# Block with two FFNs, attention and a chunked delta-rule recurrence

A Trainium2 kernel in Tile, and a series of changes to it. Each change is traced through the code, then its result is given.

The kernel runs 264 tokens, 256 prefill and 8 decode, through a first FFN, a mixing stage with attention and a chunked recurrence, and a second FFN. `gemm` loads weights in chunks of up to four 128-column blocks, splits them into a high and a low part, and accumulates three products per block in a PSUM tile. In the mixing stage `win` produces one projection per tile number `t`, tiles 0 and 1 first and the others in the order of `SEQ`, while generators such as `prep` and `chain` are advanced by `tick` between chunks. `chain` carries a 64-column state per head through four chunks of 64 tokens, and `prep` also handles the eight decode batches. Tile orders the engines through the tiles' accesses and gives each tag a fixed number of slots.

## The inputs

The reference program's inputs, by name, type and shape:

~~~text
x_prompt: float32 [1, 256, 2048]
x_sample: float32 [8, 1, 2048]
cache_k: float32 [1, 8, 128, 4, 64]
cache_v: float32 [1, 8, 128, 4, 64]
state_wkv: float32 [1, 8, 16, 64, 64]
state_shift: float32 [1, 8, 3328]
rel_bias: float32 [32, 16]
ffn1_norm: float32 [1, 2048]
ffn1_w_gate: float32 [1, 2048, 5504]
ffn1_w_up: float32 [1, 2048, 5504]
ffn1_w_down: float32 [1, 5504, 2048]
mix_norm: float32 [1, 2048]
w_in: float32 [1, 2048, 4864]
attn_sinks: float32 [1, 16]
shift_mu: float32 [1, 3328]
decay_w0: float32 [1, 1024]
decay_w2: float32 [1, 64, 1024]
aaa_a0: float32 [1, 1024]
aaa_a2: float32 [1, 64, 1024]
gate_g2: float32 [1, 128, 1024]
key_k: float32 [1, 1024]
key_a: float32 [1, 1024]
bonus_r_k: float32 [1, 16, 64]
ln_x_w: float32 [1, 1024]
ln_x_b: float32 [1, 1024]
w_out: float32 [1, 2048, 2048]
ffn2_norm: float32 [1, 2048]
ffn2_w_gate: float32 [1, 2048, 5504]
ffn2_w_up: float32 [1, 2048, 5504]
ffn2_w_down: float32 [1, 5504, 2048]
final_norm: float32 [2048]
~~~

## The kernel

This version passes the check below. Parts that the changes do not touch are left out, as marked.

~~~python
import math
from contextlib import ExitStack, nullcontext
import numpy as np
import concourse.bass as bass
import concourse.tile as tile
from concourse import mybir
F32 = mybir.dt.float32
F32R = mybir.dt.float32r
AF = mybir.ActivationFunctionType
ALU = mybir.AluOpType
AX = mybir.AxisListType
P = 128
NP = 256
NB = 8
T = NP + NB
D = 2048
KD = 16
FF = 5504
NF = 43
NPAIR = 8
NSH = 26
NIN = 38
HALF = (slice(0, 64), slice(64, 128))
PARTS = [8, 7, 7, 7, 7, 7]
BATCH = [2, 2, 2, 2]
CH, NRAW, NHL = 4, 6, 4
NACC, NM = 3, 5
NH, NQ, NT, NLD = 16, 8, 16, 6
ROW = 320
NWARM = 11
NGM, NKR, NUV, NTT, NBT = 10, 5, 3, 2, 5
LAG = (8, 8, 5, 8)
P1 = (1, 3, 1, 1)
P2 = (2, 4, 1, 1)
TURN = 4
HOP = 3
NSTEP = 3
DWAIT = (11, 13, 13, 7)
PW = (2, 1, 3, 3, 9)
PZ = (2, 4, 2, 4)
PX = (1, 2, 1, 1)
DL = 2
XA = 3
ROWS = ((0, 96), (96, 96), (192, 72))
ALPHA = math.exp(-0.5)
LKV = 26
SEQ = [('b', 0), ('b', 1), ('b', 2), ('kv', 0), ('kv', 1), ('kv', 2), ('kv', 3), ('q', 0), ('q', 1), ('q', 2), ('q', 3), ('b', 3), ('q', 4), ('q', 5), ('q', 6), ('q', 7)]
PASS = [[0, 1, 2, 3], [8, 9, 10, 11, 12, 13, 14, 15], [4, 5, 6, 7]]
VG1, VGM, VG2, VGF = 0, 16, 32, 48
VMU, VKK, VKA, VA0, VRK, VLW, VLB, VSK, VSD = 64, 90, 98, 106, 114, 122, 130, 138, 154
NVEC = 155
CID, CBO, CCM, CMK = 0, 128, 256, 384
def body(tc, I, O):
    nc = tc.nc
    V, A, G, TE, SP = nc.vector, nc.scalar, nc.gpsimd, nc.tensor, nc.sync
    cnt = [0]
    big = [None]
    def uid(s):
        cnt[0] += 1
        return f"{s}{cnt[0]}"
    def tt(e, out, a, b, op):
        return e.tensor_tensor(out=out, in0=a, in1=b, op=op)
    def stt(out, a, s, b, op0, op1):
        return V.scalar_tensor_tensor(out=out, in0=a, scalar=s, in1=b, op0=op0, op1=op1)
    def ts(e, out, a, s1, op0, s2=None, op1=None):
        k = {} if op1 is None else dict(op1=op1)
        e.tensor_scalar(out=out, in0=a, scalar1=s1, scalar2=s2, op0=op0, **k)
    def act(out, in_, f, **k):
        return A.activation(out=out, in_=in_, func=f, **k)
    def bc(ap, shape):
        return ap.broadcast_to(list(shape))
    def mm(out, lhsT, rhs, start=True, stop=True, **k):
        return TE.matmul(out, lhsT, rhs, start=start, stop=stop, **k)
    def behind(i):
        tc.add_manual_dep(i.ins, big[0].ins.name, mybir.DependencyInfo(mybir.DependencyClass.NoSync, mybir.DependencyReason.SCHED_ONLY))
        return i
    tasks = []
    def tick(hold=()):
        for g in list(tasks):
            if g not in hold and next(g, tasks) is tasks:
                tasks.remove(g)
    def drain(only, hold=()):
        while any(g in only for g in tasks):
            tick(hold)
    def spawn(g):
        tasks.append(g)
        return g
    def pause(n):
        for _ in range(n):
            yield
    with ExitStack() as ctx:
        cp = ctx.enter_context(tc.tile_pool(name="cp", bufs=1))
        sp = ctx.enter_context(tc.tile_pool(name="sp", bufs=1))
        wp = ctx.enter_context(tc.tile_pool(name="wp", bufs=1))
        pp = ctx.enter_context(tc.tile_pool(name="pp", bufs=1, space=bass.MemoryType.PSUM))
        dp = ctx.enter_context(tc.tile_pool(name="dp", bufs=1, space=bass.MemoryType.DRAM))
        cur = [None]
        def blk(tag, n, dt=F32):
            t = sp.tile([P, n * ROW + (16 if tag == "e" else 0)], dt, tag=tag, bufs=1, name=uid(tag))
            return [t[:, j * ROW:j * ROW + T] for j in range(n)]
        def pairs(*rows):
            return [(t[j], t[j - 1]) for t in rows for j in range(len(t) - 1, 0, -2)]
        def tmp(shape=(P, T), dt=F32):
            pool, n = cur[0]
            return pool.tile(list(shape), dt, tag="t", bufs=n, name=uid("t"))
        def acc():
            return pp.tile([P, 512], F32, tag="acc", bufs=NACC, name=uid("acc"))
        def mp():
            return pp.tile([P, 512], F32, tag="m", bufs=NM, name=uid("m"))
        def chunk(src, n, e, ahead=True):
            w = n * P
            with tc.high_priority() if ahead else nullcontext():
                raw = wp.tile([P, CH * P], F32, tag="raw", bufs=NRAW, name=uid("raw"))
                hi = wp.tile([P, CH * P], F32R, tag="hi", bufs=NHL, name=uid("hi"))
                lo = wp.tile([P, CH * P], F32R, tag="lo", bufs=NHL, name=uid("lo"))
                SP.dma_start(raw[:, :w], src)
                A.copy(hi[:, :w], raw[:, :w])
                tt(e, lo[:, :w], raw[:, :w], hi[:, :w].bitcast(F32), ALU.subtract)
            return hi, lo
        def gemm(ps, src, xs, step=None, rng=None, ahead=True, ready=None):
            n = len(xs)
            for k0 in range(0, n, CH):
                k1 = min(n, k0 + CH)
                if rng and k0 not in rng:
                    continue
                hi, lo = ready or chunk(src[:, k0 * P:k1 * P], k1 - k0, V, ahead)
                for k in range(k0, k1):
                    xh, xl = xs[k]
                    c = slice((k - k0) * P, (k - k0 + 1) * P)
                    mm(ps[:, :T], hi[:, c], xh, k == 0, False)
                    mm(ps[:, :T], hi[:, c], xl, False, False)
                    big[0] = mm(ps[:, :T], lo[:, c], xh, False, k == n - 1)
                if step:
                    step()
        vec = cp.tile([P, NVEC], F32, name="vec")
        C = cp.tile([P, 512], F32, name="C")
        ss = cp.tile([P, NSH, NB], F32, name="ss")
        ones = cp.tile([P, P], F32, name="ones")
        G.memset(ones, 1.0)
        eps = cp.tile([P, 2], F32, name="eps")
        G.memset(eps[:, 0:1], 1e-5)
        G.memset(eps[:, 1:2], 64e-5)
        act(eps[:, 0:1], eps[:, 0:1], AF.Copy)
        warm = mp()
        for _ in range(NWARM):
            mm(warm[:, :P], ones, ones)
        def vc(i):
            return vec[:, i:i + 1]
        class Norm:
            def __init__(self, col, to=None, sq=None, most=2, gains=None):
                self.gains = vec[:, col:col + KD] if gains is None else gains
                self.most, self.xs, self.sums = most, [], [[], []]
                self.to, self.sq, self.free = to, sq, []
            def split(self, x, pin=False):
                k = len(self.xs)
                g = self.gains[:, k:k + 1]
                hi, lo = self.to[k]
                keep = tc.keep_in_program_order if pin else lambda i: i
                ins = keep(act(hi, x, AF.Copy, scale=g))
                keep(stt(lo, x, g, hi.bitcast(F32), ALU.mult, ALU.subtract))
                self.xs.append((hi, lo))
                return ins
# ... lines 163 to 177 left out
            def rstd(self, r):
                ps = mp()
                p = self.sums[0] + self.sums[1]
                for i, q in enumerate(p):
                    mm(ps[:, :T], ones, q, i == 0, i == len(p) - 1)
                act(r, ps[:, :T], AF.Sqrt, scale=1.0 / D, bias=eps[:, 0:1])
                V.reciprocal(r, r)
                return r
        def early(pi):
            keep = tc.keep_in_program_order
            if pi == 1:
                keep(A.dma_start(vec, I["vec"]))
                keep(A.dma_start(C, I["cst"]))
                keep(A.dma_start(ss, I["shs"]))
        copies = [(n, c, b) for n, c in (("ks", "ck"), ("vs", "cv")) for b in range(NB)]
        def copy_one():
            n, c, b = copies.pop()
            tc.keep_in_program_order(A.dma_start(O[n][b, 0:127, :], I[c][b, 1:128, :]))
        def hblock(nf):
            h = cur[0][0].tile([P, max(PARTS), 2, ROW], F32R, tag="h", bufs=2, name=uid("h"))
            return [(h[:, k, 1, :T], h[:, k, 0, :T]) for k in reversed(range(nf))]
        def ffn(nrm, xr, gu, dn, nxt, load, begin=None, side=None, ready=None, end=None):
            rstd = None
            f0 = 0
            for pi, nf in enumerate(PARTS):
# ... lines 203 to 227 left out
                for f in range(f0 + n0 if first else f0, f0 + nf):
                    pgu = [acc(), acc()]
                    if first and f == n0:
                        sq = iter(range(KD))
                        def step():
                            for k in [x for _, x in zip(range(2), sq)]:
                                nrm.square(xr[k], k % 2, True)
# ... lines 235 to 249 left out
                    for j, pg, pu in now:
                        E = V if last else G
# ... lines 252 to 257 left out
                        tt(E, u, u, s, ALU.mult)
                        hi, lo = hs[j - f0]
                        A.copy(hi, u)
                        tt(E, lo, u, hi.bitcast(F32), ALU.subtract)
                if pi == len(PARTS) - 1:
                    nrm.xs = None
                for o in range(KD):
                    ps = acc()
                    gemm(ps, dn[o, :, f0 * P:(f0 + nf) * P], hs)
                    if end and pi == len(PARTS) - 1 and o == KD - 1:
                        end(ps, xr[o])
                        continue
                    stt(xr[o], ps[:, :T], 0.5, xr[o], ALU.mult, ALU.add)
                    if pi == len(PARTS) - 1:
                        nxt(o)
                f0 += nf
        def first_ffn(n2):
            def load(k0):
                return n1.split(xr[k0], True)
            def nxt(o):
                n2.split(xr[o])
                n2.square(xr[o])
                A.dma_start(xsp[o], xr[o])
            with tc.tile_pool(name="f1", bufs=1) as fp:
                cur[0] = (fp, NH)
                x0 = fp.tile([P, KD + T], F32, name="x0")
                A.dma_start(x0, I["x0"])
                n1 = Norm(VG1, pairs(*xs4), ob, gains=x0[:, 0:KD])
                xr = [x0[:, KD:]]
                at = load(0)
                with tc.issue_after(at.ins):
                    first = chunk(I["gu1"][0, 0][:, 0:CH * P], CH, V, False)
                for e, j0, j1 in ((A, 1, 2), (SP, 2, 4)):
                    xg = fp.tile([P, j1 - j0, T], F32, name=uid("x"))
                    e.dma_start(xg, I["xT"][:, j0:j1, :])
                    xr += [xg[:, j] for j in range(j1 - j0)]
                def more(q):
                    xg = fp.tile([P, 4, T], F32, tag="x", bufs=3, name=uid("x"))
                    tc.keep_in_program_order(A.dma_start(xg, I["xT"][:, q * 4:q * 4 + 4, :]))
                    xr.extend(xg[:, j] for j in range(4))
                ffn(n1, xr, I["gu1"], I["dn1"], nxt, load, more, None, first)
        def dec_state(fp, XR):
            n = 4
            keep = tc.keep_in_program_order
            shp = (P, n, 64)
            def bj(i):
                return bc(XR[:, i:i + 1, :], shp)
            for k in range(64 // n):
                r = slice(k * n, k * n + n)
                S, t1, t2 = (fp.tile(list(shp), F32, tag="sd", bufs=9, name=uid("sd")) for _ in range(3))
                SP.dma_start(S, I["st"][:, r, :])
                yield
                keep(tt(V, t1, bc(XR[:, 3, r].unsqueeze(2), shp), bj(4), ALU.mult))
                keep(tt(V, S, S, bj(1), ALU.mult))
                keep(tt(V, t2, bc(XR[:, 0, r].unsqueeze(2), shp), bj(2), ALU.mult))
                keep(tt(V, S, S, t2, ALU.subtract))
                keep(tt(V, S, S, t1, ALU.add))
                yield
                SP.dma_start(O["wkvs"][:, r, :], S)
        def mixing(n2, n3, XD, XR):
            with tc.tile_pool(name="mx", bufs=1) as mx:
                cur[0] = (mx, NT)
                return mixing_body(mx, n2, n3, XD, XR)
        def mixing_body(mx, n2, n3, XD, XR):
            def fix(shape, name):
                return mx.tile(list(shape), F32, name=name)
            def ring(shape, tag, bufs):
                return mx.tile(list(shape), F32, tag=tag, bufs=bufs, name=uid(tag))
            def load(src, shape):
                t = ring(shape, "ld", NLD)
                SP.dma_start(t, src)
                return t
# ... lines 330 to 339 left out
            PJ = [fix((P, 268), f"pj{i}") for i in range(3)]
# ... lines 341 to 344 left out
            for i in range(4):
                G.tensor_copy(unit[i * 32:i * 32 + 32, :], ident[i * 32:i * 32 + 32, i * 32:i * 32 + 32])
            half = fix((P, 16), "half")
            ts(V, half, vec[:, VKA:VKA + 16], 0.5, ALU.mult)
            less = fix((P, 8), "less")
            ts(V, less, half[:, 0:8], -1.0, ALU.mult, 1.0, ALU.add)
            mu = vec[:, VMU:VMU + NSH]
            ts(V, nmu, mu, -1.0, ALU.mult, 1.0, ALU.add)
            tt(V, ss, ss, bc(mu.unsqueeze(2), (P, NSH, NB)), ALU.mult)
            qd = fix((P, 2, NB, 4), "qd")
            nbat = len(BATCH)
            scr = [dp.tile([BATCH[b] * 16, 1024], F32, tag=f"sa{b}", name=f"sa{b}") for b in range(nbat)]
            mixed = [None] * 16
            have = [False]
            def win(t):
                ps = acc()
                gemm(ps, I["win"][t], n2.xs, tick)
                if not have[0]:
                    n2.rstd(rs)
                    have[0] = True
                return ps
            def shifted(t, d):
                ps = win(t)
                pj = PJ[t % 3]
                with tc.high_priority():
                    tt(V, pj[:, 1:1 + T], ps[:, :T], rs, ALU.mult)
                G.tensor_copy(shc[:, t, :], pj[:, NP:NP + NB + 1])
                act(d[:, :NP], pj[:, 0:NP], AF.Copy, scale=vc(VMU + t))
                A.copy(d[:, NP:], ss[:, t, :])
                stt(d, pj[:, 1:1 + T], nmu[:, t:t + 1], d, ALU.mult, ALU.add)
                return d
            la, sgl = fix((P, T), "la"), fix((P, T), "sgl")
            class Batch:
                pass
            def c4(x):
                return x[:, :NP].rearrange("p (c t) -> p c t", c=4)
            def prep(p, bt, k, xrr, xk, xv):
                lw = load(I["lw"][p], (P, 256))
                zp = mp()
                mm(zp[:, :T], lw[0:65, 0:P], tw[0:65, :])
# ... lines 385 to 387 left out
                act(sg, zp[:, :T], AF.Tanh, scale=0.5)
                ts(G, sg, sg, 0.5, ALU.mult, 0.5, ALU.add)
                act(a, ap[:, :T], AF.Tanh, scale=0.5, bias=half[:, 8 + p:9 + p])
                kk, b = tmp(), tmp()
                act(kk, xk, AF.Copy, scale=vc(VKK + p))
                act(b, kk, AF.Square)
                yield from pause(PW[0])
                nps = mp()
                mm(nps[:, :T], bo, b)
                V.reciprocal(b, nps[:, :T])
                W, Wi = tmp((P, 4, 65)), tmp((P, 4, 64))
                V.tensor_tensor_scan(Wi.rearrange("p c t -> p (c t)"), keep, sg[:, :NP], 0.0, ALU.mult, ALU.add)
                G.memset(W[:, :, 0:1], 1.0)
                act(W[:, :, 1:65], Wi, AF.Exp, scale=-ALPHA)
                act(Wi, Wi, AF.Exp, scale=ALPHA)
                tc.keep_in_program_order(act(XD[:, 1, p, :], sg[:, NP:T], AF.Exp, scale=-ALPHA))
                G.tensor_copy(wc[:, p, :], W[:, :, 64])
                yield from pause(PW[1])
                rk = tmp((P, T + 2 * NB))
                stt(b, b, 1e24, kk, ALU.min, ALU.mult)
                stt(b, a, 1.0, b, ALU.add, ALU.mult)
                act(a, a, AF.Identity, scale=half[:, p:p + 1], bias=less[:, p:p + 1])
                kx = a
                tt(V, kx, a, xk, ALU.mult)
                stt(rk[:, :T], xrr, vc(VRK + p), kx, ALU.mult, ALU.mult)
                yield
                BK, KR = ring((P, 4, 3, 64), "bk", 2), ring((P, 3, 4, 64), "kr", NKR)
                bt.KR[k] = KR
                stt(KR[:, 0], c4(kk), -0.5, W[:, :, 0:64], ALU.mult, ALU.mult)
                tt(V, KR[:, 1], c4(xrr), W[:, :, 1:65], ALU.mult)
                s4 = (P, 4, 2, 64)
                tt(V, BK[:, :, 0:3:2, :], bc(c4(b).unsqueeze(2), s4), bc(Wi.unsqueeze(2), s4), ALU.mult)
                tt(V, BK[:, :, 1, :], c4(kx), Wi, ALU.mult)
                ts(G, XD[:, 6, p, :], kk[:, NP:T], 0.5, ALU.mult)
                for i, src in ((2, b), (3, xv), (4, kx), (5, xrr)):
                    G.tensor_copy(XD[:, i, p, :], src[:, NP:T])
                dq = rk[:, T:].rearrange("p (s b) -> p s b", s=2)
                tt(G, XD[:, 7, p, :], XD[:, 1, p, :], XD[:, 5, p, :], ALU.mult)
                tt(G, dq, XD[:, 2:5:2, p, :], bc(XD[:, 5:6, p, :], (P, 2, NB)), ALU.mult)
                vp = mp()
                for tb in range(2):
# ... lines 429 to 462 left out
                for tb in range(2):
                    TE.transpose(kp[:, tb * P:(tb + 1) * P], KR[:, 0, 2 * tb:2 * tb + 2, :], ident)
                for e in range(2):
                    for h in range(2):
                        A.copy(KR[HALF[h], 0, e:4:2, :],
                               kp[HALF[e], :256].rearrange("p (c t) -> p c t", c=2)[:, :, HALF[h]])
                bp = mp()
                for c in range(4):
                    TE.transpose(bp[:, c * P:(c + 1) * P], BK[:, c, 0:2, :], ident)
                bp = bp.rearrange("p (c t) -> p c t", c=4)
                BT = ring((P, 4, P), "BT", NBT)
                A.copy(BT[:, :, HALF[0]], bp[:, :, HALF[0]])
                for h in range(2):
                    A.copy(BT[HALF[h], :, HALF[1]], bp[HALF[1 - h], :, HALF[1]])
                bt.BT[k] = BT
                yield from pause(PX[1])
                gv, dps = mp(), mp()
                for i in range(NB):
                    c, g = i // 2, i % 2
                    for h in range(2):
                        r, o = HALF[h], HALF[1 - h]
                        mm(dps[r, 2 * i:2 * i + 2], st[i // 4][r, i % 4, :], XD[r, 6:8, p, i])
                        if h == g:
                            mm(gv[r, c * 64:c * 64 + 64], bt.Gm[k][h][o, c, 0:64], bt.UV[o, c, k, r])
                A.copy(KR[:, 2], gv[:, :256].rearrange("p (c t) -> p c t", c=4))
                dv = dps[:, 0:16].rearrange("p (b s) -> p s b", s=2)
                A.copy(XD[:, 0, p, :], dv[:, 0])
                tt(G, dq, dq, XD[:, 0:4:3, p, :], ALU.mult)
                tt(V, dq[:, 0], dv[:, 1], dq[:, 0], ALU.subtract)
                tt(G, XD[:, 7, p, :], dq[:, 0], dq[:, 1], ALU.add)
                yield
                bt.left -= 1
            def newbatch(i):
                bt = Batch()
                n = BATCH[i]
                bt.i, bt.n, bt.left, bt.p0, bt.near = i, n, n, sum(BATCH[:i]), 0
                bt.KR, bt.bv = [None] * n, [None] * n
                bt.Gm = [[None, None] for _ in range(n)]
                bt.BT = [None] * n
                bt.UV = ring((P, 4, n, P), "uv", NUV)
                return bt
            def chain(bt):
                n = bt.n
                while bt.left:
                    yield
                nr = n * 16
                ng = P // nr
                nj = 32 // ng
                X = ring((ng * nr, 32, 32), "X", 1)
                Y = ring((ng * nr, nj, 32), "Xt", 1)
# ... lines 513 to 516 left out
                TT = ring((P, n * 4, 64), "TT", NTT)
# ... lines 518 to 529 left out
                YT = X[:, 0:nj, :]
                V.transpose(YT, Y)
                W, PT = ring((P, n, 3, 64), "W", 1), ring((P, n, 3, 64), "PT", 1)
                TN = PT.rearrange("p k c t -> p (k c t)")[:, :n * 128].rearrange("p (m t) -> p m t", t=32)
# ... lines 534 to 562 left out
                N = ring((P, n, 4, 64), "N", 1)
# ... lines 564 to 572 left out
                v = wb[:, :n * 256].rearrange("p (k c t) -> p k c t", k=n, c=4)
                A.copy(W, v[:, :, 1:4, :])
                v = ub[:, :n * 256].rearrange("p (k c t) -> p c k t", k=n, c=4)
                for h in range(2):
                    (A.copy, V.tensor_copy)[h](uv[HALF[h], :, :, HALF[h]], v[HALF[1 - h]])
                yield from pause(P2[bt.i])
                pb, gb = mp(), mp()
                for k in range(n):
                    for c in range(1, 4):
                        x = (k * 3 + c - 1) * 64
                        for h in range(2):
                            r, o = HALF[h], HALF[1 - h]
                            mm(pb[o, x:x + 64], W[r, k, c - 1, :], bt.BT[k][r, c, r])
                            mm(gb[r, x:x + 64], W[r, k, c - 1, :], bt.Gm[k][h][r, c, 64:128])
                v = pb[:, :n * 192].rearrange("p (k c t) -> p k c t", k=n, c=3)
                for h in range(2):
                    r = HALF[h]
                    tt(V, PT[r], v[HALF[1 - h]], bc(ident[r, r].unsqueeze(1).unsqueeze(1), (64, n, 3, 64)), ALU.add)
                v = gb[:, :n * 192].rearrange("p (k c t) -> p k c t", k=n, c=3)
                for k in range(n):
                    tt(V, bt.KR[k][:, 1, 1:4, :], v[:, k], bt.KR[k][:, 1, 1:4, :], ALU.add)
                pN, pY = mp(), mp()
                for k in range(n):
                    for c in range(4):
                        x = (k * 4 + c) * 64
                        for h in range(2):
                            r = HALF[h]
                            mm(pN[r, x:x + 64], bt.BT[k][:, c, r], uv[:, c, k, r])
                for k in range(n):
                    for c in range(4):
                        x = (k * 4 + c) * 64
                        for h in range(2):
                            mm(pY[HALF[1 - h], x:x + 64], bt.Gm[k][h][:, c, 64:128], uv[:, c, k, HALF[h]],
                               k + c == 0, c == 0, skip_group_check=True)
                tt(V, N, pN[:, :n * 256].rearrange("p (k c t) -> p k c t", k=n, c=4),
                   bc(wc[:, bt.p0:bt.p0 + n, :].unsqueeze(3), (P, n, 4, 64)), ALU.mult)
                yield from pause(PX[3])
                S = N[:, :, 0, :]
                for c in range(1, 4):
                    ps = mp()
                    for k in range(n):
                        x = (k * 4 + c) * 64
                        for h in range(2):
                            r, o = HALF[h], HALF[1 - h]
                            mm(ps[r, k * 64:k * 64 + 64], PT[r, k, c - 1, :], S[r, k])
                            mm(pY[o, x:x + 64], bt.KR[k][r, 1, c, :], S[r, k], False, True, skip_group_check=True)
                    Sn = ring((P, n, 64), "S", 3)
                    for k in range(n):
                        stt(Sn[:, k], ps[:, k * 64:k * 64 + 64], wc[:, bt.p0 + k, c:c + 1], N[:, k, c, :], ALU.mult, ALU.add)
                    S = Sn
                    yield from pause(PX[2])
                for k in range(n):
                    A.dma_start(O["wkvp"][bt.p0 + k], S[:, k])
                g2s = [load(I["g2"][bt.p0 + k], (P, P)) for k in range(n)]
                yield from gnorm(bt, pY, N, g2s)
                if len(bts) == nbat and bt is bts[-1]:
                    spawn(turned())
                yield
            def turned():
                yield from pause(TURN)
                ps, xt = mp(), mp()
                for i in range(5):
                    TE.transpose((ps, xt)[i > 3][0:64, i % 4 * P:i % 4 * P + P], XD[:, i, :, :], ident)
                yield
                for h in range(2):
                    A.copy(XR[HALF[h], 0:4], ps[0:64].rearrange("p (c t) -> p c t", c=4)[:, :, HALF[h]])
                    A.copy(XR[HALF[h], 4], xt[0:64, HALF[h]])
                yield
            def gnorm(bt, pY, N, g2s):
# ... lines 642 to 682 left out
            kvn = [None] * 2
            def kvtask(w, p, xs):
                for h in range(2):
                    r = HALF[h]
                    A.dma_start(O[("kp", "vp")[w]][p, r], xs[h % len(xs)][r, P:NP])
                    G.tensor_copy(dkv[r, w, p, :], xs[h % len(xs)][r, NP:T])
                yield
                x = xs[0]
                tp = mp()
                TE.transpose(tp[0:8, 256:384], dkv[:, w, p, :], ident)
                if w:
                    for tb in range(2):
                        TE.transpose(tp[:, tb * P:(tb + 1) * P], x[:, tb * P:(tb + 1) * P], ident)
                    Vt[p] = kvb[4 + p][:, :256].rearrange("p (c t) -> p c t", c=2)
                    A.copy(Vt[p], tp[:, :256].rearrange("p (c t) -> p c t", c=2))
                if p == 0:
                    kvn[w] = tmp((8, 256))
                A.copy(kvn[w][:, p * P:(p + 1) * P], tp[0:8, 256:384])
                if p:
                    A.dma_start(O[("ks", "vs")[w]][:, 127, :], kvn[w])
# ... lines 703 to 779 left out
            def dec_attend(att, scores):
# ... lines 781 to 819 left out
                for b in range(NB):
                    for p in range(2):
                        c0 = p * 32 + b * 4
                        for h in range(2):
                            mm(ov[HALF[h], h, c0:c0 + 4], cvs[0][:, p * P:(p + 1) * P][:, HALF[h]], pv[:, h, c0:c0 + 4])
                    cvs.pop(0)
                    if b + 2 < NB:
                        cvs.append(load(I["cv"][b + 2], (P, 256)))
                    if b % 2:
                        yield
                of = od.rearrange("p a b i -> p (a b i)")
                for h in range(2):
                    r = HALF[h]
                    tt(V, of[r], ov[r, h, :], of[r], ALU.add)
                odv[0] = od
            shifted(0, la)
            act(tw[0:64, :], la[0:64, :], AF.Tanh)
            shifted(1, sgl)
            act(sgl, sgl, AF.Tanh, scale=0.5)
            ts(G, sgl, sgl, 0.5, ALU.mult, 0.5, ALU.add)
            bat, att, bts, scores = [], [], [], []
            for kind, i in SEQ:
                if kind == "b":
                    bt = newbatch(i)
                    for k in range(BATCH[i]):
                        p = bt.p0 + k
                        x = [shifted(2 + 3 * p + j, tmp()) for j in range(3)]
                        spawn(prep(p, bt, k, *x))
                    bat.append(spawn(chain(bt)))
                    bts.append(bt)
                    if len(bat) == len(BATCH):
                        A.dma_start(O["sh"], shc)
                elif kind == "kv":
                    w, p = i // 2, i % 2
                    ps = win(LKV + i)
                    if w:
                        xs = (tmp(),)
                        with tc.high_priority():
                            tt(V, xs[0], ps[:, :T], rs, ALU.mult)
                    else:
                        xs = (kvb[p],)
                        kT[p] = xs[0]
                        with tc.high_priority():
                            tt(V, xs[0], ps[:, :T], rs, ALU.mult)
                    spawn(kvtask(w, p, xs))
                else:
                    ps = win(LKV + 4 + i)
                    q = ob[i]
                    with tc.high_priority():
                        stt(q, ps[:, :T], 0.125, rs, ALU.mult, ALU.mult)
                    att.append(spawn(attend(i, q)))
                    if i % 4 == 3:
                        scores.append(spawn(dec_scores(i // 4)))
                    if len(att) == 8:
                        att.append(spawn(dec_attend(list(att), scores)))
            n2.xs = None
            xr = blk("x1", 8) + blk("x0", 8)
            for o in range(XA):
                SP.dma_start(xr[o], xsp[o])
            def split(i, to):
                hi, lo = to
                n = T if i < 8 else NP
                A.copy(hi[:, :n], mixed[i][:, :n])
                tt((G, V)[i % 2], lo[:, :n], mixed[i][:, :n], hi[:, :n].bitcast(F32), ALU.subtract)
                mixed[i] = (hi, lo)
            def need(ks):
                return [g for i, g in enumerate(bat) if any(k // 2 == i for k in ks)] + (att[:8] if max(ks) > 7 else [])
            k0 = 0
            late = []
# ... lines 889 to 921 left out
        def second_ffn(n3, xr, XR):
            fin = Norm(VGF, most=3)
            def load(k):
                if k >= CH:
                    n3.split(xr[k], True)
            with tc.tile_pool(name="f2", bufs=1) as fp:
                cur[0] = (fp, NH)
                ys = [fp.tile([P, 4, T], F32, tag="y", bufs=4, name=uid("y")) for _ in range(4)]
                rt = fp.tile([P, 48], F32, name="rt")
                sq = fp.tile([P, NQ, T], F32, name="sq")
                n3.sq = fin.sq = [sq[:, j] for j in range(NQ)]
                def nxt(o):
                    fin.square(xr[o])
                    if o == 0:
                        act(rt[:, 7:8], fin.sums[0][0][:, 0:1], AF.Sqrt)
                    act(ys[o // 4][:, o % 4], xr[o], AF.Copy, scale=vc(VGF + o))
                def last(ps, x):
                    a, b = slice(0, 176), slice(176, T)
                    q = fin.free.pop(0)
                    u, w = fin.sums[0]
                    tt(G, w, w, u, ALU.add)
                    stt(x[:, a], ps[:, a], 0.5, x[:, a], ALU.mult, ALU.add)
                    stt(x[:, b], ps[:, b], 0.5, x[:, b], ALU.mult, ALU.add)
                    tt(V, q[:, b], x[:, b], x[:, b], ALU.mult)
                    act(q[:, a], x[:, a], AF.Square)
                    fin.sums[0] = [w, q]
                    act(ys[3][:, 3], x, AF.Copy, scale=vc(VGF + KD - 1))
# ... lines 949 to 956 left out
                def sums(i):
                    for j, (c, n) in enumerate(ROWS):
                        keep(mm(sm[0:n, j:j + 1], p[i][:, c:c + n], ones[:, 0:1], i + j == 0, i == 1, skip_group_check=True))
                def turns(k):
                    for _ in range(k):
                        j, o = todo.pop(0)
                        c, n = ROWS[j]
                        keep(TE.transpose(turn[j][0:n, o * P:o * P + P], ys[2][:, o, c:c + n], ident))
                def spread(to):
                    for j, (c, n) in enumerate(ROWS):
                        keep(TE.transpose(to[:, c:c + n], bc(rt[0:n, j:j + 1], (n, P)), ident[0:n, 0:n]))
# ... lines 968 to 973 left out
                yt = fp.tile([P, 3, 512], F32, name="yt")
# ... lines 975 to 978 left out
                turns(3)
                ends = [(rt[0:n, j:j + 1], turn[j][0:n, :], yt[0:n, j], O["yt"][c:c + n]) for j, (c, n) in enumerate(ROWS)]
                r, x, y, o = ends[0]
                act(y, x, AF.Copy, scale=r)
                SP.dma_start(o, y)
                r, x, y, o = ends[1]
                ts(V, y, x, r, ALU.mult)
                SP.dma_start(o, y)
                A.copy(rb, again[:, :T])
                r, x, y, o = ends[2]
                act(y, x, AF.Copy, scale=r)
                A.dma_start(o, y)
                for e, q, o, n, r in ((V, SP, 0, 1, rp[:, :T]), (V, A, 1, 3, rp[:, :T]), (G, SP, 4, 4, rb), (V, A, 12, 4, rp[:, :T])):
                    y = ys[o // 4][:, o % 4:o % 4 + n]
                    tt(e, y, y, bc(r.unsqueeze(1), (P, n, T)), ALU.mult)
                    d = min(o, 8)
                    q.dma_start(O["yT"][:, d:d + n, :], y)
        xsp = [dp.tile([P, T], F32, tag=f"xsp{o}", name=f"xsp{o}") for o in range(KD)]
        xs4 = [blk(f"x{i}", 8, F32R) for i in (3, 2, 1, 0)]
        kvb, ob, yb = blk("kv", 6), blk("o", 8), blk("y", 8)
        n2, n3 = Norm(VGM, pairs(*xs4), ob), Norm(VG2)
        first_ffn(n2)
        with tc.tile_pool(name="dx", bufs=1) as dx:
            XD = dx.tile([P, 8, NPAIR, NB], F32, name="XD")
            XR = dx.tile([P, 5, 64], F32, name="XR")
            second_ffn(n3, mixing(n2, n3, XD, XR), XR)
OUTS = dict(yT=(P, 12, T), yt=(T, 512), kp=(2, P, P), vp=(2, P, P), ks=(NB, P, 256), vs=(NB, P, 256),
            wkvp=(NPAIR, P, 64), wkvs=(P, 64, 64), sh=(P, NSH, NB + 1))
def _sources():
    att, o = 1536, []
    t = lambda s: np.arange(s, s + P)
    o += [t(att + 3072), t(att + 3200)]
    for p in range(8):
        o += [t(att + j * 1024 + p * P) for j in range(3)]
    o += [t(1024), t(1152), t(1280), t(1408)]
    for q in range(8):
        o.append(_qcols(q))
    return np.concatenate(o)
def _qcols(t):
    p, i = t // 4, t % 4
    return np.concatenate([np.arange(h * 64, h * 64 + 64) for h in (8 * p + i, 8 * p + 4 + i)])
def _buckets():
    n = np.arange(0, 129)
    large = 16 + (np.log(np.maximum(n, 1) / 16.0) / math.log(8.0) * 16).astype(np.int64)
    return np.where(n < 16, n, np.minimum(large, 31))
# ... lines 1024 to 1068 left out
def unlay(o):
    y = o["yT"].transpose(2, 1, 0).reshape(T, 12 * P)
    y = np.concatenate([y[:, :8 * P], o["yt"], y[:, 8 * P:]], 1)
    kv = lambda x: np.ascontiguousarray(x.reshape(2, 2, 64, P).transpose(3, 0, 1, 2)).reshape(1, 1, P, 4, 64)
    wp = o["wkvp"].reshape(16, 64, 64).transpose(0, 2, 1)[None, None]
    ws = o["wkvs"].reshape(2, 8, NB, 64, 64).transpose(2, 1, 0, 3, 4).reshape(1, NB, 16, 64, 64)
    sh = np.empty((9, NSH * P), np.float32)
    sh[:, _sources()[:NSH * P] - 1536] = o["sh"].transpose(2, 1, 0).reshape(9, NSH * P)
    c = np.ascontiguousarray
    return (c(y[None, :NP]), c(y[NP:, None]), kv(o["kp"]), kv(o["vp"]), c(wp), c(sh[None, None, 0]),
            c(o["ks"].reshape(1, NB, P, 4, 64)), c(o["vs"].reshape(1, NB, P, 4, 64)), c(ws), c(sh[None, 1:]))
def kernel(**inputs):
    import concourse.bacc as bacc
    from concourse.bass_utils import run_bass_kernel_spmd
    arrays = layout({k: np.asarray(v) for k, v in inputs.items()})
    nc = bacc.Bacc("TRN2", target_bir_lowering=False, num_devices=1, dynamic_dma_scratch_size=1024)
    I = {k: nc.dram_tensor("in_" + k, v.shape, mybir.dt.from_np(v.dtype), kind="ExternalInput").ap()
         for k, v in arrays.items()}
    O = {k: nc.dram_tensor("out_" + k, s, F32, kind="ExternalOutput").ap() for k, s in OUTS.items()}
    with tile.TileContext(nc, schedule_with_timeline_sim=True) as tc:
        body(tc, I, O)
    r = run_bass_kernel_spmd(nc, [{"in_" + k: v for k, v in arrays.items()}], core_ids=[0])
    return unlay({k: np.asarray(r.results[0]["out_" + k]) for k in OUTS})
~~~

## The check

Each version is built for the chip and then run in the instruction-level simulator with its race detector on. The run must end, and the outputs must be finite and agree with the reference within bounds. A version can fail by a data race (a PSUM bank conflict among them), a semaphore race, a deadlock, NaN or inf, wrong values, a read of memory that it has not written, or a refusal by the build. The simulator fills memory that was never written with NaN and refuses most reads of bytes that still belong to an earlier tile. Tile gives a tile its slot at its first write; tiles of one tag take their slots in the order in which the code first writes them, while other ready work may be reordered; a deadlock over slots is found when the kernel is built.

## Change 1, to the kernel above

~~~diff
--- before.py
+++ after.py
@@ -137,7 +137,8 @@
         ss = cp.tile([P, NSH, NB], F32, name="ss")
         ones = cp.tile([P, P], F32, name="ones")
         G.memset(ones, 1.0)
-        eps = cp.tile([P, 2], F32, name="eps")
+        eps = cp.tile([P, 3], F32, name="eps")
+        G.memset(eps[:, 2:3], -1.0)
         G.memset(eps[:, 0:1], 1e-5)
         G.memset(eps[:, 1:2], 64e-5)
         act(eps[:, 0:1], eps[:, 0:1], AF.Copy)
@@ -404,7 +405,7 @@
                 G.tensor_copy(wc[:, p, :], W[:, :, 64])
                 yield from pause(PW[1])
                 rk = tmp((P, T + 2 * NB))
-                stt(b, b, 1e24, kk, ALU.min, ALU.mult)
+                tt(V, b, b, kk, ALU.mult)
                 stt(b, a, 1.0, b, ALU.add, ALU.mult)
                 act(a, a, AF.Identity, scale=half[:, p:p + 1], bias=less[:, p:p + 1])
                 kx = a
@@ -586,8 +587,7 @@
                             mm(gb[r, x:x + 64], W[r, k, c - 1, :], bt.Gm[k][h][r, c, 64:128])
                 v = pb[:, :n * 192].rearrange("p (k c t) -> p k c t", k=n, c=3)
                 for h in range(2):
-                    r = HALF[h]
-                    tt(V, PT[r], v[HALF[1 - h]], bc(ident[r, r].unsqueeze(1).unsqueeze(1), (64, n, 3, 64)), ALU.add)
+                    A.copy(PT[HALF[h]], v[HALF[1 - h]])
                 v = gb[:, :n * 192].rearrange("p (k c t) -> p k c t", k=n, c=3)
                 for k in range(n):
                     tt(V, bt.KR[k][:, 1, 1:4, :], v[:, k], bt.KR[k][:, 1, 1:4, :], ALU.add)
@@ -616,9 +616,11 @@
                             r, o = HALF[h], HALF[1 - h]
                             mm(ps[r, k * 64:k * 64 + 64], PT[r, k, c - 1, :], S[r, k])
                             mm(pY[o, x:x + 64], bt.KR[k][r, 1, c, :], S[r, k], False, True, skip_group_check=True)
-                    Sn = ring((P, n, 64), "S", 3)
+                    Z, Sn = ring((P, n, 64), "Z", 2), ring((P, n, 64), "S", 3)
                     for k in range(n):
-                        stt(Sn[:, k], ps[:, k * 64:k * 64 + 64], wc[:, bt.p0 + k, c:c + 1], N[:, k, c, :], ALU.mult, ALU.add)
+                        stt(Z[:, k], S[:, k], wc[:, bt.p0 + k, c:c + 1], N[:, k, c, :], ALU.mult, ALU.add)
+                    for k in range(n):
+                        stt(Sn[:, k], ps[:, k * 64:k * 64 + 64], wc[:, bt.p0 + k, c:c + 1], Z[:, k], ALU.mult, ALU.add)
                     S = Sn
                     yield from pause(PX[2])
                 for k in range(n):
~~~

The change drops the 1e24 bound on the reciprocal in `prep`, adds an unused -1.0 column to `eps`, and moves the identity out of `PT` into a new tile `Z` that feeds `Sn`. Two things are to be checked: whether every element of `nps` is such that `b` stays finite without the bound, and whether `Z` plus the product with the bare `PT` equals the former `Sn`.

`nps` is written by `mm(nps[:, :T], bo, b)`, and `b` holds `AF.Square` of `kk` in all T = 264 columns: 256 prefill tokens and 8 decode tokens, with no padding column. The old `ALU.min` with 1e24 changed a value only where the sum lay below 1e-24, so where the channels summed were all under 1e-12. `xk` comes from `shifted`, which scales each projection by `rs`, the normalising reciprocal root from `n2.rstd(rs)`. For the check's inputs, sums of squares at that scale are far above 1e-24, so the reciprocal is finite and the bound returned it unchanged.

Call the copied product M. Formerly `PT` was M plus the identity, so `ps` was MᵀS + S and `Sn` was wc·MᵀS + wc·S + N. Now `ps` is MᵀS, `Z[:, k]` is wc·S + N, and the second `stt` adds wc·MᵀS with the same `wc[:, bt.p0 + k, c:c + 1]`. The sum is the same for c = 1, 2, 3. `A.copy(PT[HALF[h]], v[HALF[1 - h]])` runs for both halves, so all of `PT` is written.

Verdict: it passes the check.

Result: the version passed the check.

## Change 2, to the kernel above

~~~diff
--- before.py
+++ after.py
@@ -44,6 +44,7 @@
 ROWS = ((0, 96), (96, 96), (192, 72))
 ALPHA = math.exp(-0.5)
 LKV = 26
+AHEAD = range(3, 30)
 SEQ = [('b', 0), ('b', 1), ('b', 2), ('kv', 0), ('kv', 1), ('kv', 2), ('kv', 3), ('q', 0), ('q', 1), ('q', 2), ('q', 3), ('b', 3), ('q', 4), ('q', 5), ('q', 6), ('q', 7)]
 PASS = [[0, 1, 2, 3], [8, 9, 10, 11, 12, 13, 14, 15], [4, 5, 6, 7]]
 VG1, VGM, VG2, VGF = 0, 16, 32, 48
@@ -117,13 +118,13 @@
                 A.copy(hi[:, :w], raw[:, :w])
                 tt(e, lo[:, :w], raw[:, :w], hi[:, :w].bitcast(F32), ALU.subtract)
             return hi, lo
-        def gemm(ps, src, xs, step=None, rng=None, ahead=True, ready=None):
+        def gemm(ps, src, xs, step=None, rng=None, ahead=True, ready=None, kept=None):
             n = len(xs)
             for k0 in range(0, n, CH):
                 k1 = min(n, k0 + CH)
                 if rng and k0 not in rng:
                     continue
-                hi, lo = ready or chunk(src[:, k0 * P:k1 * P], k1 - k0, V, ahead)
+                hi, lo = kept if kept and k1 == n else ready or chunk(src[:, k0 * P:k1 * P], k1 - k0, V, ahead)
                 for k in range(k0, k1):
                     xh, xl = xs[k]
                     c = slice((k - k0) * P, (k - k0 + 1) * P)
@@ -271,6 +272,26 @@
                     if pi == len(PARTS) - 1:
                         nxt(o)
                 f0 += nf
+        def split_early(fp):
+            todo = [(I["win"][t][:, 12 * P:], [kept[t - AHEAD[0], :, e] for e in range(2)]) for t in AHEAD]
+            raw, parts = [], []
+            while todo or raw or parts:
+                if parts:
+                    to, both = parts.pop()
+                    for d, x in zip(to, both):
+                        SP.dma_start(d, x.bitcast(F32) if len(d.shape) == 2 else x.bitcast(F32).rearrange("p (k c) -> p k c", k=2))
+                if raw:
+                    to, x = raw.pop()
+                    hi, lo = (fp.tile([P, CH * P], F32R, tag=n, bufs=2, name=uid(n)) for n in ("eh", "el"))
+                    A.copy(hi, x)
+                    tt(V, lo, x, hi.bitcast(F32), ALU.subtract)
+                    parts.append((to, (hi, lo)))
+                if todo:
+                    src, to = todo.pop(0)
+                    x = fp.tile([P, CH * P], F32, tag="er", bufs=2, name=uid("er"))
+                    SP.dma_start(x, src)
+                    raw.append((to, x))
+                yield
         def first_ffn(n2):
             def load(k0):
                 return n1.split(xr[k0], True)
@@ -295,7 +316,9 @@
                     xg = fp.tile([P, 4, T], F32, tag="x", bufs=3, name=uid("x"))
                     tc.keep_in_program_order(A.dma_start(xg, I["xT"][:, q * 4:q * 4 + 4, :]))
                     xr.extend(xg[:, j] for j in range(4))
-                ffn(n1, xr, I["gu1"], I["dn1"], nxt, load, more, None, first)
+                side = split_early(fp)
+                ffn(n1, xr, I["gu1"], I["dn1"], nxt, load, more, side, first)
+                assert next(side, side) is side
         def dec_state(fp, XR):
             n = 4
             keep = tc.keep_in_program_order
@@ -356,9 +379,21 @@
             scr = [dp.tile([BATCH[b] * 16, 1024], F32, tag=f"sa{b}", name=f"sa{b}") for b in range(nbat)]
             mixed = [None] * 16
             have = [False]
+            early = {}
+            def fetch(t):
+                if t not in AHEAD:
+                    return
+                if not early:
+                    early[None] = sp.tile([P, 8 * ROW], F32, tag="o", bufs=1, name=uid("o"))
+                x = early[None][:, i % 2 * 8 * P:(i % 2 + 1) * 8 * P]
+                with tc.high_priority():
+                    SP.dma_start(x.rearrange("p (e c) -> p e c", e=2), kept[i])
+                early[AHEAD[i]] = [x[:, e * CH * P:(e + 1) * CH * P].bitcast(F32R) for e in range(2)]
             def win(t):
                 ps = acc()
-                gemm(ps, I["win"][t], n2.xs, tick)
+                if t + 1 == AHEAD[0] or t in AHEAD:
+                    fetch(AHEAD.index(t) + 1 if t in AHEAD else 0)
+                gemm(ps, I["win"][t], n2.xs, tick, kept=early.get(t))
                 if not have[0]:
                     n2.rstd(rs)
                     have[0] = True
@@ -838,6 +873,7 @@
             act(sgl, sgl, AF.Tanh, scale=0.5)
             ts(G, sgl, sgl, 0.5, ALU.mult, 0.5, ALU.add)
             bat, att, bts, scores = [], [], [], []
+            ob = None
             for kind, i in SEQ:
                 if kind == "b":
                     bt = newbatch(i)
@@ -864,6 +900,7 @@
                     spawn(kvtask(w, p, xs))
                 else:
                     ps = win(LKV + 4 + i)
+                    ob = ob or blk("o", 8)
                     q = ob[i]
                     with tc.high_priority():
                         stt(q, ps[:, :T], 0.125, rs, ALU.mult, ALU.mult)
@@ -993,6 +1030,7 @@
                     tt(e, y, y, bc(r.unsqueeze(1), (P, n, T)), ALU.mult)
                     d = min(o, 8)
                     q.dma_start(O["yT"][:, d:d + n, :], y)
+        kept = dp.tile([len(AHEAD), P, 2, CH * P], F32, tag="kept", name="kept")
         xsp = [dp.tile([P, T], F32, tag=f"xsp{o}", name=f"xsp{o}") for o in range(KD)]
         xs4 = [blk(f"x{i}", 8, F32R) for i in (3, 2, 1, 0)]
         kvb, ob, yb = blk("kv", 6), blk("o", 8), blk("y", 8)
~~~

The change splits the last weight chunk of some `win` tiles during the first FFN, stores the parts in `kept`, and adds `fetch` to bring them back through a tile of tag "o". Two things are to be checked: whether any entry of `early` that `win(t)` passes to `gemm` holds the weights of that `t`, and whether tag "o" can pass from the old `ob` through `early[None]` to `blk("o", 8)`.

`fetch` takes `t` but indexes with `i`, which is the `i` of `for kind, i in SEQ:`. `win(t)` passes it `AHEAD.index(t) + 1`, which is t − 2, so its body first runs in `win(5)`. It stores under `AHEAD[i]`, that is 3 + i: key 3 from `win(5)` on, key 4 from `win(8)`, key 5 from `win(14)`, key 6 from `win(29)`. Tiles 3 to 6 are finished by then, and no tile number recurs. `early.get(t)` is None in every `win(t)`, so `gemm` splits all four chunks from `I["win"][t]`; the fetched data has no reader.

Tag "o" has one slot. The old `ob` held the squares, last read through `n2.rstd(rs)` in `win(0)`; then `early[None]` takes the slot at its first DMA. `blk("o", 8)` is first written by the `stt` of q 0. `early[None]` is also written by six DMAs of batch 3, coded after q 3, but these read only `kept` and need nothing from a `q`. They complete while that `stt` waits, and the slot passes on.

Verdict: it passes the check.

Result: the version passed the check.

## Change 3, to the kernel above

~~~diff
--- before.py
+++ after.py
@@ -586,8 +586,7 @@
                             mm(gb[r, x:x + 64], W[r, k, c - 1, :], bt.Gm[k][h][r, c, 64:128])
                 v = pb[:, :n * 192].rearrange("p (k c t) -> p k c t", k=n, c=3)
                 for h in range(2):
-                    r = HALF[h]
-                    tt(V, PT[r], v[HALF[1 - h]], bc(ident[r, r].unsqueeze(1).unsqueeze(1), (64, n, 3, 64)), ALU.add)
+                    A.copy(PT[HALF[h]], v[HALF[1 - h]])
                 v = gb[:, :n * 192].rearrange("p (k c t) -> p k c t", k=n, c=3)
                 for k in range(n):
                     tt(V, bt.KR[k][:, 1, 1:4, :], v[:, k], bt.KR[k][:, 1, 1:4, :], ALU.add)
@@ -616,9 +615,11 @@
                             r, o = HALF[h], HALF[1 - h]
                             mm(ps[r, k * 64:k * 64 + 64], PT[r, k, c - 1, :], S[r, k])
                             mm(pY[o, x:x + 64], bt.KR[k][r, 1, c, :], S[r, k], False, True, skip_group_check=True)
-                    Sn = ring((P, n, 64), "S", 3)
+                    Z, Sn = ring((P, n, 64), "Z", 2), ring((P, n, 64), "S", 3)
+                    tt(G, Z, S, bc(wc[:, bt.p0:bt.p0 + n, c:c + 1], (P, n, 64)), ALU.mult)
+                    tt(G, Z, Z, N[:, :, c, :], ALU.add)
                     for k in range(n):
-                        stt(Sn[:, k], ps[:, k * 64:k * 64 + 64], wc[:, bt.p0 + k, c:c + 1], N[:, k, c, :], ALU.mult, ALU.add)
+                        stt(Sn[:, k], ps[:, k * 64:k * 64 + 64], wc[:, bt.p0 + k, c:c + 1], Z[:, k], ALU.mult, ALU.add)
                     S = Sn
                     yield from pause(PX[2])
                 for k in range(n):
~~~

The change copies `PT` without the identity and has GpSimd form `Z` from `S`, `wc` and `N`, which replaces `N` as the addend of `Sn`. Two things are to be checked: whether `Z` plus the scaled product with the bare `PT` equals the former `Sn` for each `c`, and whether the two slots of tag "Z" fit in `mx` and are reused only after their readers.

`ps` is the product of `PT` transposed and `S`. With M for the copied values, the old `PT` was M plus the identity, giving `Sn` = wc·(MᵀS + S) + N. Now `ps` is MᵀS. The first GpSimd step forms S·wc, with column `c` broadcast over 64 for each of the n = 2 pairs, and the second adds `N[:, :, c, :]`. The `stt` multiplies `ps` by `wc[:, bt.p0 + k, c:c + 1]`, the same factor, and adds `Z[:, k]`. The result is wc·MᵀS + wc·S + N for c = 1, 2, 3; at c = 1 `S` is `N[:, :, 0, :]`. All inputs of GpSimd lie in SBUF.

A `Z` tile has 2 × 64 floats, 512 bytes per partition, so the tag adds 1 KiB to `mx`, whose whole size the printed lines do not show. Each tile is taken, written by two steps and read by two `stt` with no `yield` between. A third `Z` therefore waits only for readers coded before its own first write, and Tile releases the slot after them. No wait for a "Z" slot points forward, so none of them closes a circle.

Verdict: it passes the check.

Result: the version passed the check.

## Change 4, on top of change 1

~~~diff
--- before.py
+++ after.py
@@ -395,7 +395,9 @@
                 yield from pause(PW[0])
                 nps = mp()
                 mm(nps[:, :T], bo, b)
-                V.reciprocal(b, nps[:, :T])
+                A.copy(b, nps[:, :T])
+                ts(G, b, b, 1e-24, ALU.max)
+                tt(G, b, b, bc(eps[:, 2:3], (P, T)), ALU.pow)
                 W, Wi = tmp((P, 4, 65)), tmp((P, 4, 64))
                 V.tensor_tensor_scan(Wi.rearrange("p c t -> p (c t)"), keep, sg[:, :NP], 0.0, ALU.mult, ALU.add)
                 G.memset(W[:, :, 0:1], 1.0)
@@ -617,8 +619,8 @@
                             mm(ps[r, k * 64:k * 64 + 64], PT[r, k, c - 1, :], S[r, k])
                             mm(pY[o, x:x + 64], bt.KR[k][r, 1, c, :], S[r, k], False, True, skip_group_check=True)
                     Z, Sn = ring((P, n, 64), "Z", 2), ring((P, n, 64), "S", 3)
-                    for k in range(n):
-                        stt(Z[:, k], S[:, k], wc[:, bt.p0 + k, c:c + 1], N[:, k, c, :], ALU.mult, ALU.add)
+                    tt(G, Z, S, bc(wc[:, bt.p0:bt.p0 + n, c:c + 1], (P, n, 64)), ALU.mult)
+                    tt(G, Z, Z, N[:, :, c, :], ALU.add)
                     for k in range(n):
                         stt(Sn[:, k], ps[:, k * 64:k * 64 + 64], wc[:, bt.p0 + k, c:c + 1], Z[:, k], ALU.mult, ALU.add)
                     S = Sn
~~~

The change replaces the reciprocal of `nps` by a ScalarE copy, a GpSimd max with 1e-24 and a GpSimd power, and moves the computation of `Z` to GpSimd. Two things are to be checked: whether the power with the broadcast `eps[:, 2:3]` yields a finite reciprocal in every element of `b`, and whether the broadcast of `wc` gives `Z` the same values per `k` and `c` as before.

`G.memset(eps[:, 2:3], -1.0)` fills the column that `bc(eps[:, 2:3], (P, T))` repeats over all 264 columns, so every element of `b` is raised to −1. The Trainium skill's page "PSUM — Partial Sum Buffer" says that GpSimd cannot access PSUM; here `A.copy(b, nps[:, :T])` first brings the sums into SBUF. That copy reads what `mm(nps[:, :T], bo, b)` wrote, so it overwrites the squares only after the matmul has consumed them. `ts(G, b, b, 1e-24, ALU.max)` makes every base at least 1e-24 and positive. The power is then a reciprocal of at most 1e24, finite even for a sum of zero.

`wc[:, bt.p0:bt.p0 + n, c:c + 1]` has the shape (P, 2, 1), and the broadcast repeats its last axis 64 times. For pair `k` that is `wc[:, bt.p0 + k, c]`, the per-partition scalar which the former `stt` used. The second step adds `N[:, :, c, :]`, whose plane `k` is the former addend. Tile orders the two GpSimd steps and the `stt` that reads `Z[:, k]`, so `Z` keeps its values.

Verdict: it passes the check.

Result: the version passed the check.

## Change 5, on top of change 4

~~~diff
--- before.py
+++ after.py
@@ -480,18 +480,25 @@
                 bt.BT[k] = BT
                 yield from pause(PX[1])
                 gv, dps = mp(), mp()
-                for i in range(NB):
-                    c, g = i // 2, i % 2
+                for c in range(6):
+                    for h in range(2):
+                        mm(dps[HALF[h], 2 * c:2 * c + 2], st[c // 4][HALF[h], c % 4, :], XD[HALF[h], 6:8, p, c])
                     for h in range(2):
                         r, o = HALF[h], HALF[1 - h]
-                        mm(dps[r, 2 * i:2 * i + 2], st[i // 4][r, i % 4, :], XD[r, 6:8, p, i])
-                        if h == g:
+                        if c < 4:
                             mm(gv[r, c * 64:c * 64 + 64], bt.Gm[k][h][o, c, 0:64], bt.UV[o, c, k, r])
+                        else:
+                            i = c + 2
+                            mm(dps[o, 2 * i:2 * i + 2], st[1][r, i % 4, :], XD[r, 6:8, p, i])
                 A.copy(KR[:, 2], gv[:, :256].rearrange("p (c t) -> p c t", c=4))
-                dv = dps[:, 0:16].rearrange("p (b s) -> p s b", s=2)
-                A.copy(XD[:, 0, p, :], dv[:, 0])
+                both = st[0][:, 0, 0:16]
+                A.copy(both, dps[:, 0:16])
+                dv = both.rearrange("p (b s) -> p s b", s=2)
+                G.tensor_copy(XD[:, 0:8:7, p, 0:6], dv[:, :, 0:6])
+                for h in range(2):
+                    G.tensor_copy(XD[HALF[h], 0:8:7, p, 6:8], dv[HALF[1 - h], :, 6:8])
                 tt(G, dq, dq, XD[:, 0:4:3, p, :], ALU.mult)
-                tt(V, dq[:, 0], dv[:, 1], dq[:, 0], ALU.subtract)
+                tt(G, dq[:, 0], XD[:, 7, p, :], dq[:, 0], ALU.subtract)
                 tt(G, XD[:, 7, p, :], dq[:, 0], dq[:, 1], ALU.add)
                 yield
                 bt.left -= 1
~~~

The change reorders the `dps` matmuls, sends batches 6 and 7 to the opposite partition half of `dps`, and routes the results through `st[0]` into `XD` with GpSimd copies. Two things are to be checked: whether matmuls from different row halves into the same partitions of `dps` never write its bank at once, and whether the swapped halves of `dv` reach the matching partitions of `XD`.

In the first inner loop, `mm(dps[HALF[h], 2 * c:2 * c + 2], st[c // 4][HALF[h], c % 4, :], XD[HALF[h], 6:8, p, c])` writes half `h` of `dps` from operands on the same half. For c = 4 its h = 1 pass writes partitions 64–127, columns 8–9, from operands on partitions 64–127. The next matmul is h = 0 of the second loop with `i = c + 2` = 6: `r` is 0–63 and `o` is 64–127. It writes `dps[64:128]`, columns 12–13, from operands on partitions 0–63.

Both write one bank, in the same two quadrants, from different row halves, with nothing between them. The Trainium skill's page "PSUM — Partial Sum Buffer" says that such row tiles may not access one bank and quadrant at once, and that with one or two columns the sums come out silently wrong. These have two columns, so a chip is harmed too. That is a data race.

The swapped copies are sound in address: `dv[HALF[1 - h], :, 6:8]` goes to `XD[HALF[h], 0:8:7, p, 6:8]`, the half whose rows were multiplied. They would carry raced sums.

Verdict: it fails with a data race.

Result: the version failed with a data race.

~~~text
PsumBankConflict: PSUM bank conflict (core 0): PE WRITE(m2158_11525) and the earlier PE WRITE(m2158_11525) both use PSUM bank 2, partitions 64-95, and nothing orders them: the earlier instruction is PE instruction #6940 and engine PE is only synchronized with PE instructions through #6908. PSUM collision: two Tensor Engine matmuls from different row tiles (stationary operands at SBUF partitions 64 and 0, tiling mode 64x64) write the same PSUM bank quadrant (partitions 64-127 and 64-127) without ordering. The PE array runs different row tiles of one tiling mode concurrently; on trn2 this is NRT error 1004 (PSUM_COLLISION) at 4 or more fp32 columns per matmul and silently wrong sums at 1-2 columns. Order the two with a semaphore wait, or put them on different banks. (neuron-cc's scheduler fences such pairs, in a pass concourse does not run; Tile serializes the accesses to each PSUM bank.)
[cut]
~~~

## Change 6, on top of change 4

~~~diff
--- before.py
+++ after.py
@@ -618,11 +618,9 @@
                             r, o = HALF[h], HALF[1 - h]
                             mm(ps[r, k * 64:k * 64 + 64], PT[r, k, c - 1, :], S[r, k])
                             mm(pY[o, x:x + 64], bt.KR[k][r, 1, c, :], S[r, k], False, True, skip_group_check=True)
-                    Z, Sn = ring((P, n, 64), "Z", 2), ring((P, n, 64), "S", 3)
-                    tt(G, Z, S, bc(wc[:, bt.p0:bt.p0 + n, c:c + 1], (P, n, 64)), ALU.mult)
-                    tt(G, Z, Z, N[:, :, c, :], ALU.add)
+                    Sn = ring((P, n, 64), "S", 3)
                     for k in range(n):
-                        stt(Sn[:, k], ps[:, k * 64:k * 64 + 64], wc[:, bt.p0 + k, c:c + 1], Z[:, k], ALU.mult, ALU.add)
+                        stt(Sn[:, k], ps[:, k * 64:k * 64 + 64], wc[:, bt.p0 + k, c:c + 1], N[:, k, c, :], ALU.mult, ALU.add)
                     S = Sn
                     yield from pause(PX[2])
                 for k in range(n):
~~~

The change removes `Z` and its two GpSimd steps, so that `Sn` is formed from `ps`, `wc` and `N` alone. Two things are to be checked: whether `Sn` still contains the previous state `S` scaled by `wc`, given what is written into `PT`, and whether the three slots of tag "S" are reused only after the matmuls and the `O["wkvp"]` store have read them.

`PT` is written by `A.copy(PT[HALF[h]], v[HALF[1 - h]])` in the version it starts from: it holds the bare product M, without the identity. `mm(ps[r, k * 64:k * 64 + 64], PT[r, k, c - 1, :], S[r, k])` therefore gives MᵀS. There, the state itself entered through `Z`, which was wc·S + N. The new `stt` computes wc·MᵀS + `N[:, k, c, :]`, and the term wc·S appears nowhere.

At c = 1 the state read is `N[:, :, 0, :]`, which is right, so the matmul into `pY` for tokens 64–127 is right. The `Sn` of c = 1 already lacks its term wc·S. It feeds `pY` at c = 2, from token 128 on, then c = 3, and the last state goes to `O["wkvp"]`. Prefill outputs and the stored state are wrong, while the decode batches, which go through `XD`, take no part in this loop.

Tag "S" has three slots, one per `c` of a batch. Tile frees each only after its matmuls and, for the last, the `A.dma_start` have read it. The slots are in order; the values are not.

Verdict: it gives wrong values.

Result: the version gave wrong values.

~~~text
output 0 (1, 256, 2048): relative error 2.532e-01 (under 2e-2 is asked for); farthest at (0, 134, 928): -5.386933326721191 for 34.57545852661133
output 1 (8, 1, 2048): relative error 3.789e-06 (under 2e-2 is asked for); farthest at (5, 0, 1001): 8.406417846679688 for 8.407013893127441
output 2 (1, 1, 128, 4, 64): relative error 1.252e-06 (under 2e-2 is asked for); farthest at (0, 0, 24, 1, 1): -1.3357287645339966 for -1.3357371091842651
output 3 (1, 1, 128, 4, 64): relative error 1.261e-06 (under 2e-2 is asked for); farthest at (0, 0, 120, 3, 12): -0.5355622172355652 for -0.5355696678161621
output 4 (1, 1, 16, 64, 64): relative error 5.884e-01 (under 2e-2 is asked for); farthest at (0, 0, 0, 1, 50): 3.6664719581604004 for -5.507696628570557
[cut]
~~~

## Change 7, on top of change 2

~~~diff
--- before.py
+++ after.py
@@ -385,14 +385,13 @@
                     return
                 if not early:
                     early[None] = sp.tile([P, 8 * ROW], F32, tag="o", bufs=1, name=uid("o"))
-                x = early[None][:, i % 2 * 8 * P:(i % 2 + 1) * 8 * P]
+                x = early[None][:, t % 2 * 8 * P:(t % 2 + 1) * 8 * P]
                 with tc.high_priority():
-                    SP.dma_start(x.rearrange("p (e c) -> p e c", e=2), kept[i])
-                early[AHEAD[i]] = [x[:, e * CH * P:(e + 1) * CH * P].bitcast(F32R) for e in range(2)]
+                    SP.dma_start(x.rearrange("p (e c) -> p e c", e=2), kept[t - AHEAD[0]])
+                early[t] = [x[:, e * CH * P:(e + 1) * CH * P].bitcast(F32R) for e in range(2)]
             def win(t):
                 ps = acc()
-                if t + 1 == AHEAD[0] or t in AHEAD:
-                    fetch(AHEAD.index(t) + 1 if t in AHEAD else 0)
+                fetch(t + 1)
                 gemm(ps, I["win"][t], n2.xs, tick, kept=early.get(t))
                 if not have[0]:
                     n2.rstd(rs)
~~~

The change makes `fetch` index `kept`, `early` and the half of the buffer by the tile number `t`, and has `win(t)` call `fetch(t + 1)`. Two things are to be checked: whether the half of `early[None]` read by `win(t)` still holds the weights of `t` in the order of `SEQ`, and whether `blk("o", 8)` can take its slot without a cyclic wait on readers of `early[None]`.

`SEQ` runs tiles 2–19, then the `kv` tiles 26–29, then q 0 to q 3 as tiles 30–33, and only then batch 3 with tiles 20–25. `win(19)` calls `fetch(20)`, which fills half 0. `win(27)` calls `fetch(28)`, which refills half 0. When `win(20)` takes `early.get(20)`, its view holds the weights of tile 28. That fault would show only in a run; the slots are settled before, in the build.

Tag "o" has one slot, held by `early[None]`. The `stt` of q 0 is the first write of `blk("o", 8)` and waits until every reader of `early[None]` is done. Those include the last-chunk matmuls of `win(20)` to `win(25)`, since `early` has an entry for each.

Those matmuls need an "acc" slot, and `NACC` is 3. The results of q 0, q 1 and q 2 occupy all three, and each is freed only by its `stt` into `ob`. q 3 waits for a fourth, and `win(20)` comes after q 3 in the tag's order. So `ob` waits for `win(20)`, and `win(20)` waits for `ob`: a deadlock.

Verdict: it deadlocks.

Result: the version deadlocked.

~~~text
DeadlockException: Deadlock detected!
Tile x12973_15858 (needed by I-15860, InstDMACopy from kernel.py::914) is waiting for a slot of tag 'x1' of pool 'sp' (bufs=1); all of that tag's slots are held by x14_109.
Tile TT2954_15775 (needed by I-15776, InstMemset from kernel.py::553) is waiting for a slot of tag 'TT' of pool 'mx' (bufs=2); all of that tag's slots are held by TT2385_12603, TT2557_13614.
Tile ld2695_14325 (needed by I-14326, InstDMACopy from kernel.py::351) is waiting for a slot of tag 'ld' of pool 'mx' (bufs=6); all of that tag's slots are held by ld2584_13781, ld2585_13783, ld2610_13910, ld2611_13912, ld2647_14081, ld2648_14083.
Tile o2578_13740 (needed by I-13741, InstTensorScalarPtr from kernel.py::65) is waiting for a slot of tag 'o' of pool 'sp' (bufs=1); all of that tag's slots are held by o2060_10818.
[cut]
~~~
